# A change to a kernel

A Trainium2 kernel in Tile. Each change is traced through the code before it is run; then its result is given, and at the end why.

## The inputs

From the reference program:

~~~python
D_MODEL = 1024
BATCH = 1
SEQ = 512
DEPTH = 1
CHUNK = 64
Q_BLOCK = 128
EPS = 1e-6
DN_HEADS = 8
DN_DK = 128
DN_DV = 128
DN_CONV = 4
MLA_HEADS = 8
MLA_NOPE = 128
MLA_ROPE = 64
MLA_DV = 128
MLA_KV_RANK = 256
ROPE_THETA = 10000.0
D_FF = 2816
FFN_CONV = 3
DN_QK = DN_HEADS * DN_DK
DN_V = DN_HEADS * DN_DV
MLA_QD = MLA_HEADS * (MLA_NOPE + MLA_ROPE)
MLA_VD = MLA_HEADS * MLA_DV
IN_SPLITS = (DN_QK, DN_QK, DN_V, DN_V, DN_HEADS, DN_HEADS, MLA_QD, MLA_KV_RANK, MLA_ROPE, D_MODEL, D_MODEL)
D_IN = DN_QK * 2 + DN_V * 2 + DN_HEADS * 2 + MLA_QD + MLA_KV_RANK + MLA_ROPE + 2 * D_MODEL
PLE_DIM = 256
BRANCH_WIDTH = D_MODEL // 2
N_BRANCH = 4
SG_BLOCK = 128
SG_GROUPS = 4
SG_WIDTH = BRANCH_WIDTH
GLA_HEADS = 4
GLA_DK = 64
GLA_DV = BRANCH_WIDTH // GLA_HEADS
GLA_RANK = 16
GLA_TAU = 16.0
ATT_HEADS = 8
ATT_HD = BRANCH_WIDTH // ATT_HEADS
ATT_BAND = 9
MAX_REL = 256
REL_TABLE = CHUNK + MAX_REL
CONV_WIDTH = BRANCH_WIDTH
CONV_K = 31
D_FF_2 = 4 * D_MODEL
def setup_inputs(seed=0):
    out = dict(first_inputs(seed))
    for name, value in second_inputs(seed + 1).items():
        if name != "x":
            out[name + "_2"] = value
    return out
def setup_inputs(seed=0):
    import zlib
    import numpy as np
    out = dict(_drawn_inputs(seed))
    spreads = {}
    factors = {'norm1_w': 8.0,
     'dn_norm_w': 8.0,
     'mla_kv_norm_w': 8.0,
     'mla_w_uk': 3.143,
     'mla_q_norm_w': 8.0,
     'mla_k_norm_w': 8.0,
     'norm2_w': 7.398,
     'ffn_conv_b': 26.603,
     'sg_ln_g_2': 35.832,
     'sg_ln_b_2': 64.0,
     'gla_b_a_2': 16.563,
     'gla_norm_g_2': 31.984,
     'conv_dw_b_2': 70.896,
     'conv_ln_g_2': 200.0,
     'conv_ln_b_2': 200.0,
     'b_gate_2': 51.735,
     'norm3_g_2': 200.0,
     'b_ple_gate_2': 200.0,
     'norm1_g_2': 5.079,
     'sg_b_2': 25.296,
     'gla_w_a2_2': 4.927,
     'att_rel_bias_2': 31.533,
     'norm2_g_2': 8.0,
     'p_2': 8.0,
     'w_ple_gate_2': 8.0,
     'w_ple_2': 8.0}
    for name, (base, spread) in spreads.items():
        noise = np.random.default_rng([zlib.crc32(name.encode()), seed]).standard_normal(out[name].shape)
        drawn = base * np.exp(spread * noise) if base else spread * noise
        out[name] = __import__('jax').numpy.asarray(drawn.astype(out[name].dtype))
    for name, factor in factors.items():
        out[name] = (out[name] * factor).astype(out[name].dtype)
    return out
~~~

## The kernel

This version passes the check below. Parts that the changes do not touch are left out, as marked.

~~~python
from contextlib import ExitStack
import numpy as np
import concourse.bass as bass
import concourse.tile as tile
from concourse import mybir
F32 = mybir.dt.float32
F32R = mybir.dt.float32r
I32 = mybir.dt.int32
AF = mybir.ActivationFunctionType
ALU = mybir.AluOpType
AX = mybir.AxisListType
P = 128
T = 512
D = 1024
KD = 8
EPS = 1e-6
# ... lines 17 to 24 left out
VO = {}
# ... lines 26 to 48 left out
DNAMES = {_n for _n, _ in DCONSTS}
# ... lines 50 to 52 left out
def constants():
# ... lines 54 to 71 left out
    for h in range(2):
        for kind in range(2):
            for p in range(4):
                sel[64 + kind * 8 + 2 * p + h, h * 8 + kind * 4 + p] = 1.0
# ... lines 76 to 91 left out
def layout(i):
# ... lines 93 to 121 left out
    a["vecs"] = np.ascontiguousarray(np.concatenate([parts[n] for n, _ in VECS], axis=1))
# ... lines 123 to 129 left out
    a["w_dn"] = wtiles(w[:, :4096])
# ... lines 131 to 168 left out
def merge(*lists):
    items = []
    for pri, l in enumerate(lists):
        lo, hi, l = l if isinstance(l, tuple) else (0.0, 0.9 if pri == 0 else 1.0, l)
        for i, f in enumerate(l):
            items.append((lo + (hi - lo) * (i + 0.5) / len(l), pri, i, f))
    items.sort(key=lambda t: t[:3])
    for it in items:
        it[3]()
# ... lines 178 to 180 left out
def _body(ctx, tc, A):
    nc = tc.nc
    PS = bass.MemoryType.PSUM
    def pool(name, bufs=1, space=None, side="left"):
        if space is None:
            return tc.tile_pool(name=name, bufs=bufs, side=side, reuse_waits="tile")
        return tc.tile_pool(name=name, bufs=bufs, space=space, reuse_waits="tile")
# ... lines 188 to 201 left out
    def V(name, i=0, n=1):
        o, _ = VO[name]
# ... lines 204 to 206 left out
    before, group = [], []
# ... lines 208 to 212 left out
    def actf(func, **kw):
        if func not in (AF.Ln, AF.Exp):
            i = nc.scalar.activation(func=func, **kw)
            after(i, group)
            before.append(i)
            table[0] = None
            return i
        if table[0] is None:
            table[0] = tc.keep_in_program_order(nc.scalar.preload_act_table_set("natural_log_exp_and_others"))
            after(table[0], before)
            before.clear()
            group.clear()
        i = nc.scalar.activation(func=func, **kw)
        after(i, [table[0]])
        group.append(i)
        return i
    def acts(func, **kw):
        i = nc.scalar.activation(func=func, **kw)
        before.append(i)
        table[0] = None
        return i
    def rsqrt(pl, src, n, scale, bias):
# ... lines 235 to 237 left out
        nc.vector.tensor_scalar(out=a, in0=src, scalar1=scale, scalar2=bias, op0=ALU.mult, op1=ALU.add)
# ... lines 239 to 241 left out
        for _ in range(3):
# ... lines 243 to 246 left out
    def split_by(src, s, hi, lo):
        nc.scalar.activation(out=hi, in_=src, func=AF.Copy, scale=s)
        nc.vector.scalar_tensor_tensor(out=lo, in0=src, scalar=s, in1=hi.bitcast(F32), op0=ALU.mult, op1=ALU.subtract)
    def split(src, hi, lo):
        nc.scalar.activation(out=hi, in_=src, func=AF.Copy)
        nc.vector.tensor_tensor(out=lo, in0=src, in1=hi.bitcast(F32), op=ALU.subtract)
    def wload(src, kt, n):
        sp = SP[0]
        raw = sp.tile([P, CH], F32, tag="raw", name="raw", bufs=2)
        hi = sp.tile([P, CH], F32R, tag="hi", name="hi")
        lo = sp.tile([P, CH], F32R, tag="lo", name="lo")
        m = kt * n
        nc.sync.dma_start(out=raw[:, :m].rearrange("p (k c) -> p k c", k=kt), in_=src)
        split(raw[:, :m], hi[:, :m], lo[:, :m])
        return (hi[:, :m].rearrange("p (k c) -> p k c", k=kt), lo[:, :m].rearrange("p (k c) -> p k c", k=kt))
    def mm3(ps, wh, wl, xh, xl, start, stop):
        nc.tensor.matmul(ps, wh, xh, start=start, stop=False)
        nc.tensor.matmul(ps, wh, xl, start=False, stop=False)
        nc.tensor.matmul(ps, wl, xh, start=False, stop=stop)
    PSM = [None]
    def proj(w, xs, kt=KD, m=P, k0=0, ps=None, start=True, stop=True):
        xh, xl = xs
        wh, wl = w if isinstance(w, tuple) else wload(w, kt, m)
        if ps is None:
            ps = PSM[0].tile([P, T], F32, tag="mm", name="mm")
        o = ps if m == P else ps[:m]
        for k in range(kt):
            mm3(o, wh[:, k], wl[:, k], xh[:, k0 + k], xl[:, k0 + k],
                start and k == 0, stop and k == kt - 1)
        return ps
    def ada_steps(pl):
# ... lines 278 to 280 left out
        def one(j):
            if j % 4 == 0:
                st["am"] = pl.tile([P, 4, 2], F32, tag="am", name="am", bufs=2)
            for jj in (j, j + 1):
                for q in range(2):
                    raw = pl.tile([P, T], F32, tag="adraw", name="adraw", bufs=2)
                    qs = slice(q * T, q * T + T)
                    nc.sync.dma_start(out=raw, in_=A["w_adaT"][8 + jj][:, qs])
                    nc.vector.tensor_tensor_reduce(out=raw, in0=raw, in1=cb[:, qs], scale=1.0, scalar=0.0,
                                                   op0=ALU.mult, op1=ALU.add, accum_out=st["am"][:, jj % 4, q:q + 1])
            if j % 4 == 2:
                o = mod[:, 14 + j:18 + j]
                nc.vector.tensor_tensor(out=o, in0=st["am"][:, :, 0], in1=st["am"][:, :, 1], op=ALU.add)
                nc.vector.tensor_tensor(out=o, in0=o, in1=V("b_ada", 14 + j, 4), op=ALU.add)
        st = {}
        return [lambda j=j: one(j) for j in range(0, 32, 2)]
    def rms_rstd(pl, pst, src, kt, n, eps_ap):
        ps = pst.tile([P, T], F32, tag="st", name="stps")
        acc = None
        for k in range(kt):
            sq = pl.tile([P, T], F32, tag="sq", name="sq", bufs=2)
            nc.scalar.activation(out=sq, in_=src(k), func=AF.Square)
# ... lines 303 to 318 left out
    PSM[0] = psx.enter_context(pool("psm", 2, PS))
    hp_ = actx.enter_context(pool("hp"))
    H2t = hp_.tile([P, 2, KD, T], F32R, name="H")
    H = (H2t[:, 0], H2t[:, 1])
# ... lines 323 to 325 left out
    PRE = {}
    with pool("st0", 4, PS) as pst, pool("w0", 1) as w0:
# ... lines 328 to 338 left out
        def rows(j, m):
            raw = w0.tile([P, 2, D], F32, tag="ad", name="ad2", bufs=6)
# ... lines 341 to 345 left out
        def cols_(c0, m):
            ps = pst.tile([P, T], F32, tag="st", name="adrow")
            for q in range(2):
                raw = w0.tile([P, 4, T], F32, tag="ad", name="ad4", bufs=6)
# ... lines 350 to 355 left out
            pc = pst.tile([P, T], F32, tag="st", name="adcol")
            for i in range(4):
                nc.tensor.matmul(pc[:, i:i + 1], row[:, i * P:i * P + P], C("ones")[0:1, 0:1], start=True, stop=True)
            nc.vector.tensor_tensor(out=mod[:, m:m + 4], in0=pc[:, 0:4], in1=V("b_ada", m, 4), op=ALU.add)
        def modulate(k0, k1):
            nc.vector.scalar_tensor_tensor(out=s1[:, k0:k1], in0=mod[:, 8 + k0:8 + k1], scalar=1.0,
                                           in1=V("norm1_w", k0, k1 - k0), op0=ALU.add, op1=ALU.mult)
            for k in range(k0, k1):
                nc.scalar.activation(out=X0[:, k], in_=X0[:, k], func=AF.Identity, scale=s1[:, k:k + 1],
                                     bias=mod[:, k:k + 1])
                split(X0[:, k], H[0][:, k], H[1][:, k])
        ss = pst.tile([P, T], F32, tag="st", name="ssx")
        for k in range(KD):
            sq = w0.tile([P, T], F32, tag="sq", name="sq", bufs=3)
            nc.scalar.activation(out=sq, in_=X0[:, k], func=AF.Square)
            nc.tensor.matmul(ss, C("ones"), sq, start=(k == 0), stop=(k == KD - 1))
        rstd = w0.tile([P, T], F32, name="rstd")
        actf(AF.Ln, out=rstd, in_=ss, scale=1.0 / D, bias=eps)
        actf(AF.Exp, out=rstd, in_=rstd, scale=-0.5)
        for k in range(KD):
            nc.vector.tensor_tensor(out=X0[:, k], in0=X0[:, k], in1=rstd, op=ALU.mult)
        cols_(T, 8)
        rows(0, 0)
        rows(2, 2)
        modulate(0, 4)
        cols_(0, 4)
        PRE[8] = wload(A["w_dn"][8], KD, P)
        PRE["misc"] = wload(A["w_misc"], KD, 80)
        for j in range(4, KD, 2):
            rows(j, 8 + j)
            modulate(j, j + 2)
    OA = oap.tile([P, KD, T], F32, tag="oab", name="OA")
    dctx = ExitStack()
    dA = dctx.enter_context(pool("dA"))
# ... lines 390 to 396 stand in the diff
    DC[0] = DCt
    nc.sync.dma_start(out=DCt, in_=A["dconsts"])
    def small(name):
        return dB.tile([P, 8, 4], F32, name=name)
    beta, G, gc, egc, kds = small("beta"), small("G"), small("gc"), small("egc"), small("kds")
    eglA, eglB = small("eglA"), small("eglB")
    al, t1, t2 = small("al"), small("t1"), small("t2")
    ea = dB.tile([P, 4], F32, name="ea")
    bc4 = [P, 8, 4]
    mab = dA.tile([80, T], F32, tag="cacc", name="mab", bufs=2)
    def misc():
        mps = proj(PRE.pop("misc"), H, m=80)
        nc.scalar.activation(out=krraw, in_=mps[0:64], func=AF.Copy)
        nc.scalar.activation(out=mab[64:80], in_=mps[64:80], func=AF.Copy)
    def ab():
        aps = ppre.tile([P, T], F32, tag="pre", name="aps")
        selap = C("sel")
        for c in range(8):
            for h in range(2):
# ... lines 416 to 430 left out
    def decay():
        gps = ppre.tile([P, T], F32, tag="pre", name="gps")
        Gf = G.rearrange("p c e -> p (c e)")
        for n, lh in enumerate(("trit", "bdones", "onesA", "onesB")):
            nc.tensor.matmul(gps[:, n * 32:n * 32 + 32], C(lh), Gf, start=True, stop=True)
        def gv(n):
            return gps[:, n * 32:n * 32 + 32].rearrange("p (c e) -> p c e", e=4)
        nc.vector.tensor_copy(out=gc, in_=gv(0))
        actf(AF.Exp, out=egc, in_=gc)
        nc.vector.tensor_tensor(out=t1, in0=gv(1), in1=gc, op=ALU.subtract)
        actf(AF.Exp, out=kds, in_=t1)
        actf(AF.Exp, out=eglA, in_=gv(2))
        actf(AF.Exp, out=eglB, in_=gv(3))
    tri_b = C("tri").unsqueeze(1).to_broadcast([P, 8, 64])
    trin_b = C("trin").unsqueeze(1).to_broadcast([P, 8, 64])
    ATT = [dB.tile([P, 4, P], F32, name=f"att{n}") for n in range(4)]
    for t in ATT:
        nc.gpsimd.memset(t, 0.0)
    Cl16 = dA.tile([P, 4, P], F32, name="Cl16")
    Cl32 = dA.tile([P, 4, P], F32, name="Cl32")
    nc.gpsimd.memset(Cl16, 0.0)
# ... lines 452 to 459 stand in the diff
            nc.vector.scalar_tensor_tensor(out=acc[:, s:], in0=ps[:, :T - s], scalar=V("dn_conv", widx * 4 + 3 - s),
                                           in1=acc[:, s:], op0=ALU.mult, op1=ALU.add)
# ... lines 462 to 487 stand in the diff
            ssp = pst.tile([P, T], F32, tag="st", name="ssp")
            for s in range(4):
                kind, h = divmod(s, 2)
                sq = dA.tile([P, 8, 64], F32, tag="dsq", name="dsq", bufs=2)
                nc.scalar.activation(out=sq, in_=st["KQ"][:, :, s], func=AF.Square)
                for c in range(8):
                    nc.tensor.matmul(ssp[64 * h:64 * h + 64, kind * 8 + c:kind * 8 + c + 1], sq[:, c],
                                     C("ones", 0, 1), start=True, stop=True)
            a, r = rsqrt(dB, ssp[:, 0:16], 16, 1.0, EPS)
            rq = dB.tile([P, 8], F32, tag="rq", name="rq", bufs=2)
            egq = dB.tile([P, 8], F32, tag="egq", name="egq", bufs=2)
            rki = dB.tile([P, 8], F32, tag="rki", name="rki")
            bp = dB.tile([P, 8], F32, tag="bp", name="bp")
            kdp = dB.tile([P, 8], F32, tag="kdp", name="kdp")
            nc.vector.tensor_tensor(out=bp, in0=r[:, 0:8], in1=r[:, 0:8], op=ALU.mult)
            nc.vector.tensor_tensor(out=bp, in0=bp, in1=beta[:, :, p], op=ALU.mult)
            nc.vector.tensor_tensor(out=st["E"], in0=st["E"], in1=bp.unsqueeze(2).to_broadcast(bc), op=ALU.mult)
# ... lines 505 to 509 left out
        def estep():
            GT = dA.tile([P, 8, 64], F32, tag="dsq", name="GT", bufs=2)
            nc.vector.tensor_tensor(out=GT, in0=tri_b, in1=G[:, :, p].unsqueeze(2).to_broadcast(bc), op=ALU.mult)
            gb = pst.tile([P, T], F32, tag="st", name="gb")
            nc.tensor.matmul(gb, C("bdones"), GT.rearrange("p c t -> p (c t)"), start=True, stop=True)
            E = dA.tile([P, 8, 64], F32, tag="E", name="E")
# ... lines 516 to 521 left out
            st["kd"], st["ut"], st["wt"], st["U"], st["X"], st["kp"], st["vt"] = [], [], [], [], [], [], []
        def kkstep(b):
            KQ, E, Cc = st["KQ"], st["E"], st["C"]
            kk = ppre.tile([P, 4, P], F32, tag="pre", name="kk")
            for c4 in range(4):
                c = 4 * b + c4
                for h in range(2):
                    nc.tensor.matmul(kk[64 * h:64 * h + 64, c4].rearrange("p (a t) -> p a t", a=2),
                                     KQ[:, c, h], KQ[:, c, h::2], start=True, stop=True)
            cs = slice(4 * b, 4 * b + 4)
            at = ATT[(2 * p + b) % 4]
            nc.vector.tensor_tensor(out=Cc[:, cs], in0=kk[:, :, 0:64], in1=E[:, cs], op=ALU.mult)
            for h in range(2):
                r0 = 64 * h
                nc.vector.tensor_tensor(out=at[r0:r0 + 64, :, r0:r0 + 64], in0=kk[r0:r0 + 64, :, 64:128],
                                        in1=E[r0:r0 + 64, cs], op=ALU.mult)
            scr = A["scr"][p]
            for h in range(2):
                for q4 in range(4):
                    r0 = h * 64 + q4 * 16
                    q0 = (h * 4 + q4) * 8 + 4 * b
                    nc.sync.dma_start(out=scr[0, q0:q0 + 4].rearrange("c j i -> j c i"),
                                      in_=Cc[r0:r0 + 16, cs, q4 * 16:q4 * 16 + 16])
        def tk(b):
            tp = ppre.tile([P, 4, P], F32, tag="pre", name="tpk")
            for c4 in range(4):
                nc.tensor.transpose(tp[:, c4], st["KQ"][:, 4 * b + c4, 0:2].rearrange("p h t -> p (h t)"), C("ident"))
            kp = dA.tile([P, 4, P], F32, tag="kp", name="kp", bufs=2)
            kd = dB.tile([P, 4, P], F32, tag="kd", name="kd", bufs=3)
            nc.vector.tensor_tensor(out=kp, in0=tp, in1=egc[:, 4 * b:4 * b + 4, p].unsqueeze(2).to_broadcast([P, 4, P]),
                                    op=ALU.mult)
            for c4 in range(4):
                nc.scalar.activation(out=kd[:, c4], in_=tp[:, c4], func=AF.Copy, scale=st["kdp"][:, 4 * b + c4:4 * b + c4 + 1])
            st["kp"].append(kp)
            st["kd"].append(kd)
        def tv(b):
            tp = ppre.tile([P, 4, P], F32, tag="pre", name="tpv")
            for c4 in range(4):
                nc.tensor.transpose(tp[:, c4], st["vf"][:, 4 * b + c4].rearrange("p h t -> p (h t)"), C("ident"))
            vt = dA.tile([P, 4, P], F32, tag="vt", name="vt", bufs=2)
            nc.vector.tensor_tensor(out=vt, in0=tp, in1=st["rki"][:, 4 * b:4 * b + 4].unsqueeze(2).to_broadcast([P, 4, P]),
                                    op=ALU.mult)
            st["vt"].append(vt)
        def load_bk():
# ... lines 566 to 569 left out
        def subst(ks):
            BK, UK = st["BK"], st["UK"]
            for k in ks:
                w = 16 - k
                TK = dA.tile([64, 256], F32, tag="TK", name="TK")
                tk = TK[:, :k * w].rearrange("p (a b) -> p a b", a=k)
                nc.vector.tensor_tensor(out=tk, in0=BK[:, 0:k, k:k + 1].to_broadcast([64, k, w]),
                                        in1=UK[:, k:k + 1, k:16].to_broadcast([64, k, w]), op=ALU.mult)
                nc.vector.tensor_tensor(out=UK[:, 0:k, k:16], in0=UK[:, 0:k, k:16], in1=tk, op=ALU.subtract)
        def wback():
# ... lines 580 to 585 left out
            for b in range(2):
# ... lines 587 to 598 left out
                st["U"].append(U)
                st["X"].append(Xb)
        def bdmm(lh, rh):
            pp = ppre.tile([P, 4, P], F32, tag="pre", name="pp")
            for c4 in range(4):
                nc.tensor.matmul(pp[:, c4], lh[:, c4], rh[:, c4], start=True, stop=True)
            return pp
        def lvl_steps(b):
            cs = slice(4 * b, 4 * b + 4)
            t = {}
            def s0():
                Cc = st["C"]
                for g in range(4):
                    r0 = 32 * g
                    i0 = (r0 % 64) + 16
                    nc.scalar.activation(out=Cl16[r0:r0 + 16, :, r0 + 16:r0 + 32], in_=Cc[r0:r0 + 16, cs, i0:i0 + 16],
                                         func=AF.Copy)
                for h in range(2):
                    r0 = 64 * h
                    nc.scalar.activation(out=Cl32[r0:r0 + 32, :, r0 + 32:r0 + 64], in_=Cc[r0:r0 + 32, cs, 32:64],
                                         func=AF.Copy)
                t["P"] = dA.tile([P, 4, P], F32, tag="Pb", name="Pb")
                pp = bdmm(Cl16, st["X"][b])
                nc.scalar.activation(out=t["P"], in_=pp, func=AF.Copy)
            def s1():
                Xb = st["X"][b]
                pp = bdmm(st["U"][b], t["P"])
                nc.vector.tensor_tensor(out=Xb, in0=Xb, in1=pp, op=ALU.subtract)
            def s2():
                U = st["U"][b]
                pp = bdmm(t["P"], U)
                nc.vector.tensor_tensor(out=U, in0=U, in1=pp, op=ALU.subtract)
            def s3():
                t["P"] = dA.tile([P, 4, P], F32, tag="Pb", name="Pb2")
                pp = bdmm(Cl32, st["X"][b])
                nc.scalar.activation(out=t["P"], in_=pp, func=AF.Copy)
            def s5():
                pp = bdmm(st["U"][b], st["vt"][b])
                ut = dB.tile([P, 4, P], F32, tag="ut", name="ut", bufs=3)
                nc.scalar.activation(out=ut, in_=pp, func=AF.Copy)
                st["ut"].append(ut)
            def s6():
                pp = bdmm(st["kp"][b], st["U"][b])
                wt = dB.tile([P, 4, P], F32, tag="wt", name="wt", bufs=3)
                nc.scalar.activation(out=wt, in_=pp, func=AF.Copy)
                st["wt"].append(wt)
# ... lines 645 to 655 stand in the diff
            b, c4 = divmod(c, 4)
            if c == 0:
                st["o"] = dB.tile([P, 8, P], F32, tag="o", name="o")
                st["ss"] = dB.tile([P, 8], F32, tag="os", name="os", bufs=2)
# ... lines 660 to 675 stand in the diff
            o, vn, S = st["o"], st["vn"], st.get("S")
            if c < 7:
                Sn = dB.tile([P, 2, P], F32, tag="S", name="S", bufs=2)
                for h in range(2):
                    ss = psS.tile([P, P], F32, tag="S", name="ss")
                    nc.tensor.matmul(ss, st["kd"][b][64 * h:64 * h + 64, c4], vn[64 * h:64 * h + 64],
                                     start=True, stop=True)
                    if c == 0:
                        nc.vector.tensor_copy(out=Sn[:, h], in_=ss)
                    else:
                        egl = (eglA, eglB)[h]
# ... lines 687 to 693 stand in the diff
                nc.vector.scalar_tensor_tensor(out=o[:, c], in0=pc[:, 1], scalar=st["egq"][:, c:c + 1], in1=o[:, c],
                                               op0=ALU.mult, op1=ALU.add)
            junk = dB.tile([P, P], F32, tag="junk", name="junk")
            nc.scalar.activation(out=junk, in_=o[:, c], func=AF.Square, accum_out=st["ss"][:, c:c + 1])
        def post():
# ... lines 699 to 706 stand in the diff
                    sl = slice(256 * b, 256 * b + 256)
                    nc.vector.scalar_tensor_tensor(
# ... lines 709 to 728 stand in the diff
        g0 = [misc, ab, decay] if t == 0 else []
        if 1 <= t <= 4:
            pr, l0, l1 = pre_steps(t - 1)
        pj = proj_steps(t) if t < 4 else gate_steps("w_gdn", range(4 * (t - 4), 4 * (t - 4) + 4), GT4, g_alloc)
        if t >= 2:
# ... lines 734 to 741 stand in the diff
    PI = 3.1415925
    yg = rctx.enter_context(pool("yg2", 1, side="right"))
    mctx = ExitStack()
    def ya_step(m):
        yp = proj(A["w_out_dn"][m], (OAs[:, 0], OAs[:, 1]))
        g = GT4[m // 4][:, m % 4]
        nc.vector.scalar_tensor_tensor(out=g, in0=g, scalar=1.0, in1=yp, op0=ALU.add, op1=ALU.mult)
    mpx = ExitStack()
    pst = mpx.enter_context(pool("mst", 1, PS))
    psc = mpx.enter_context(pool("psc", 2, PS))
    ptp = mpx.enter_context(pool("ptp", 1, PS))
    pov = mpx.enter_context(pool("pov", 1, PS))
    m1 = mctx.enter_context(pool("m1"))
    ckh = m1.tile([P, 2, T], F32R, name="ckh")
    ckl = m1.tile([P, 2, T], F32R, name="ckl")
    cosT = m1.tile([P, T], F32, name="cosT")
    sinT = m1.tile([P, T], F32, name="sinT")
# ... lines 759 to 761 left out
    def rope(raw, wn, wsn, dst, pl):
# ... lines 763 to 766 left out
        nc.vector.scalar_tensor_tensor(out=dst, in0=raw, scalar=V(wn), in1=cosT, op0=ALU.mult, op1=ALU.mult)
        nc.vector.scalar_tensor_tensor(out=sw, in0=sw, scalar=V(wsn), in1=sinT, op0=ALU.mult, op1=ALU.mult)
        nc.vector.tensor_tensor(out=dst, in0=dst, in1=sw, op=ALU.add)
    with pool("m0") as m0:
# ... lines 771 to 787 left out
        for m in range(2):
            ps = proj(A["w_ckv"][m], H)
# ... lines 790 to 807 left out
    VT2 = kqp.tile([P, 2, 4, 2, P], F32, tag="KQ", name="VT2")
    MS = [dict() for _ in range(4)]
    def BLOCKS(sc, tr, pv):
        return [(sc, 0), (sc, 1), (tr, 0), (pv, 0), (tr, 1), (sc, 2), (pv, 1), (tr, 2), (sc, 3), (pv, 2), (tr, 3), (pv, 3)]
    def stageA(h):
        hp, hh = divmod(h, 2)
        st = MS[hp]
        rr = slice(64 * hh, 64 * hh + 64)
        def vstep():
            wh, wl = wload(A["w_uv"][hp], 2, 256)
            VT = VT2[:, hp % 2]
            for th in range(2):
                ps = PSM[0].tile([P, 2, 256], F32, tag="mm", name="vps")
# ... lines 821 to 829 left out
        def qrstep():
            qrr = m2.tile([P, T], F32, tag="qrr", name="qrr", bufs=1)
            ps = proj(A["w_qr"][hp], H)
# ... lines 833 to 846 left out
        def qstep():
            qps = proj(A["w_qn"][h], H)
            sq = squares(qps)
            nc.vector.tensor_tensor(out=sq[rr], in0=sq[rr], in1=st["qsq"][rr], op=ALU.add)
            s_ = pst.tile([P, T], F32, tag="st", name="mst")
# ... lines 852 to 860 left out
        def kstep():
            kps = proj(A["w_uk"][h], (ckh, ckl), kt=2)
            sq = squares(kps)
            nc.vector.tensor_tensor(out=sq[0:64], in0=sq[0:64], in1=ksq[0:64], op=ALU.add)
            s_ = pst.tile([P, T], F32, tag="st", name="mst")
# ... lines 866 to 874 left out
    def stageB(h):
        hp, hh = divmod(h, 2)
        st = MS[hp]
        rr = slice(64 * hh, 64 * hh + 64)
        def scores(qb):
# ... lines 880 to 884 left out
            mm3(sc[:, :W], qh[:, qs], ql[:, qs], kh[:, :W], kl[:, :W], True, False)
# ... lines 886 to 899 left out
        def trans(qb):
            N = P * (qb + 1)
            pm = st["pm", qb]
            tp = ptp.tile([P, T], F32, tag="tp", name="tp")
            for kb in range(qb + 1):
                nc.tensor.transpose(tp[:, kb * P:kb * P + P], pm[:, kb * P:kb * P + P], C("ident"))
            pT = m2.tile([P, T], F32, tag="pT", name="pT")
            nc.scalar.activation(out=pT[:, :N], in_=tp[:, :N], func=AF.Copy)
# ... lines 908 to 921 left out
    def gml(m):
        gp = proj(A["w_gml"][m], H)
        sgs[m] = yg.tile([P, T], F32, tag="sg", name="sg", bufs=3)
        acts(func=AF.Tanh, out=sgs[m], in_=gp, scale=0.5)
    for t in range(9):
# ... lines 927 to 931 left out
        merge(sb, sa, yf)
    mpx.close()
    mctx.close()
    with pool("mx") as mx_:
# ... lines 936 to 939 left out
        def yb(m):
            yp = proj(A["w_out_mla"][m], (OBs[:, 0], OBs[:, 1]))
# ... lines 942 to 966 left out
            ps = pst.tile([P, T], F32, tag="st", name="nps")
# ... lines 968 to 972 left out
        def xsplit(dst, k, g):
            nc.scalar.activation(out=dst[:, 0, k], in_=X[:, k], func=AF.Copy, scale=g)
            nc.vector.scalar_tensor_tensor(out=dst[:, 1, k], in0=X[:, k], scalar=g, in1=dst[:, 0, k].bitcast(F32),
# ... lines 976 to 983 left out
        for m in range(8):
            ps = proj(A["w_o"][m], (MXs[:, 0], MXs[:, 1]))
# ... lines 986 to 989 left out
    psm = PSM[0]
# ... lines 991 to 995 left out
    with pool("f2", 2) as f2, pool("fst", 1, PS) as pst:
        H2 = hx.tile([P, 2, KD, T], F32R, tag="H", name="H2")
# ... lines 998 to 1001 left out
        for q in range(2):
            wh, wl = wload(A["w_ple"][4 * q:4 * q + 4].rearrange("m p k c -> p m k c"), 8, P)
            for m4 in range(4):
                ps = psm.tile([P, T], F32, tag="mm", name="plps")
                for k in range(2):
                    mm3(ps, wh[:, 2 * m4 + k], wl[:, 2 * m4 + k], PTs[:, 0, k], PTs[:, 1, k], k == 0, k == 1)
# ... lines 1008 to 1018 left out
        with pool("f1") as f1:
            FF = f1.tile([P, 2, 22, T], F32R, name="FF")
            for f in range(22):
                pa = proj(A["ffn_up"][f], (H2h, H2l))
# ... lines 1023 to 1028 left out
                pv = proj(A["ffn_up"][22 + f], (H2h, H2l))
                nc.vector.tensor_tensor(out=fa, in0=pv, in1=fa, op=ALU.mult)
                split(fa, FF[:, 0, f], FF[:, 1, f])
            XU = hx.tile([P, 2, KD, T], F32R, tag="H", name="XU")
            acc = norm_new()
            for m in range(8):
                ps = None
                for k0, k1 in ((0, 8), (8, 15), (15, 22)):
                    ps = proj(A["ffn_down"][m][:, k0:k1], (FF[:, 0], FF[:, 1]), kt=k1 - k0, k0=k0, ps=ps,
# ... lines 1038 to 1046 left out
    XN_ = (XN[:, 0], XN[:, 1])
    XU_ = (XU[:, 0], XU[:, 1])
    MG = x1p.tile([P, KD, T], F32, name="MG")
    sgp = bctx.enter_context(pool("sgp", 2))
    def tok_steps(w, dst_fn):
        ws = {}
        def one(hf, tb):
            if tb == 0:
                ws[hf] = [wload(w[hf][:, 4 * q:4 * q + 4], 4, 256) for q in range(2)]
            ps = psm.tile([P, T], F32, tag="mm", name="tps")
            ts = slice(tb * P, tb * P + P)
            o_ = ps[:, :256]
            for k in range(KD):
                wh, wl = ws[hf][k // 4]
                xh, xl = XN[:, 0, k, ts], XN[:, 1, k, ts]
                nc.tensor.matmul(o_, xh, wh[:, k % 4], start=(k == 0), stop=False)
                nc.tensor.matmul(o_, xh, wl[:, k % 4], start=False, stop=False)
                nc.tensor.matmul(o_, xl, wh[:, k % 4], start=False, stop=(k == KD - 1))
            dst_fn(tb, slice(hf * 256, hf * 256 + 256), o_)
        return [lambda hf=hf, tb=tb: one(hf, tb) for hf in range(2) for tb in range(4)]
    def branch_steps(n, Y, last=None):
        def one(m):
            gp = proj(A["w_ga4"][n, m], XN_)
            sg = sgp.tile([P, T], F32, tag="sg", name="bsg")
            acts(AF.Tanh, out=sg, in_=gp, scale=0.5, bias=hs[:, n * 8 + m:n * 8 + m + 1])
            yp = proj(A["w_br"][n, m], Y(), kt=4)
            if n == 0:
                nc.vector.scalar_tensor_tensor(out=MG[:, m], in0=sg, scalar=1.0, in1=yp, op0=ALU.add, op1=ALU.mult)
            else:
                nc.vector.scalar_tensor_tensor(out=sg, in0=sg, scalar=1.0, in1=yp, op0=ALU.add, op1=ALU.mult)
                nc.vector.tensor_tensor(out=MG[:, m], in0=MG[:, m], in1=sg, op=ALU.add)
            if last is not None:
                last(m)
        return [lambda m=m: one(m) for m in range(8)]
# ... lines 1081 to 1089 left out
    pst = cpx.enter_context(pool("cst", 1, PS))
# ... lines 1091 to 1094 left out
    def conf_proj(m):
        raw = m < 2
        src = XU_ if raw else XN_
        gp = proj(A["w_cg"][m], src)
        sg = sgp.tile([P, T], F32, tag="sg", name="csg")
        if raw:
            nc.vector.tensor_tensor(out=sg, in0=gp, in1=rstd1, op=ALU.mult)
            acts(AF.Tanh, out=sg, in_=sg, scale=0.5)
        else:
            acts(AF.Tanh, out=sg, in_=gp, scale=0.5)
        ap_ = proj(A["w_ca"][m], src)
# ... lines 1106 to 1116 left out
    def conv(m, r):
        for s in r:
# ... lines 1119 to 1121 left out
            if s == r[0]:
                tc.keep_in_program_order(i)
    def xn_steps():
        def one(k):
            h = ca.tile([P, T], F32, tag="nh", name="nh", bufs=2)
            nc.vector.scalar_tensor_tensor(out=h, in0=X[:, k], scalar=V("n1g", k), in1=rstd1, op0=ALU.mult, op1=ALU.mult)
            split(h, XN[:, 0, k], XN[:, 1, k])
        return [lambda k=k: one(k) for k in range(KD)]
# ... lines 1130 to 1137 left out
    def yad(i):
        if YAD[0] is None:
            YAD[0] = hx.tile([P, 2, 2, 4, T], F32R, tag="H", name="YAD")
# ... lines 1141 to 1143 left out
    dpx = ExitStack()
    dst = dpx.enter_context(pool("dst", 1, PS))
# ... lines 1146 to 1156 left out
    def su(m):
        ps = proj(A["w_su"][m], XN_)
        acts(AF.Gelu_apprx_tanh, out=u[:, m], in_=ps)
    mvs = sa.tile([P, 4, 2], F32, name="mvs")
    def sln():
# ... lines 1162 to 1165 left out
        _, r = rsqrt(sa, mvs[:, :, 1], 4, 1.0, EPS)
# ... lines 1167 to 1171 left out
    def smix(g):
        Y = yad(0)
        ps = dst.tile([P, T], F32, tag="st", name="mxp")
# ... lines 1175 to 1185 left out
    merge(dense, conv_list[:13])
    dpx.close()
# ... lines 1188 to 1199 left out
    def g_a():
        ps = proj(A["w_ga"], XN_, m=16)
        nc.scalar.activation(out=gar, in_=ps[0:16], func=AF.Copy)
    def g_k(m):
        ps = proj(A["w_gk"][m], XN_)
        nc.scalar.activation(out=kg[:, m], in_=ps, func=AF.Copy)
    def g_q(m):
        ps = proj(A["w_gq"][m], XN_)
# ... lines 1208 to 1211 left out
        ps = pst.tile([P, T], F32, tag="st", name="cps")
# ... lines 1213 to 1235 left out
    merge(glap + br0[0:4], conv_list[13:])
# ... lines 1237 to 1241 left out
    gst = gpx.enter_context(pool("gst", 2, PS))
# ... lines 1243 to 1246 left out
    def g_pre(m):
        ps = gst.tile([P, T], F32, tag="st", name="zps")
# ... lines 1249 to 1268 left out
    def g_tr(m):
        za = gst_[m]["za"]
        kdt = gs.tile([P, 4, P], F32, tag="zb", name="kdt", bufs=2)
        tp = gst.tile([P, 4, P], F32, tag="st", name="tpg")
        for tb in range(4):
            nc.tensor.transpose(tp[:, tb], za[:, tb * P:tb * P + P], C("ident"))
        nc.scalar.activation(out=kdt, in_=tp, func=AF.Copy)
# ... lines 1276 to 1293 left out
        op_ = gst.tile([P, 4, P], F32, tag="st", name="ogp")
# ... lines 1295 to 1302 left out
    def g_norm():
        _, r = rsqrt(gs, ost.rearrange("p a h -> p (a h)"), 16, 1.0 / 128, EPS)
# ... lines 1305 to 1309 left out
    def g_r(h):
        rg = gs.tile([P, T], F32, tag="rg", name="rg", bufs=1)
        ps = proj(A["w_gr"][h], XN_)
# ... lines 1313 to 1315 left out
    def g_fin(h):
        YB = YBs[0]
        rg = gst_[0]["rg"]
        tp = gst.tile([P, 4, P], F32, tag="st", name="tpo2")
        for tb in range(4):
            nc.tensor.transpose(tp[:, tb], og[:, tb, h * P:h * P + P], C("ident"))
        t = gs.tile([P, T], F32, tag="za", name="got", bufs=2)
        nc.vector.scalar_tensor_tensor(out=t, in0=tp.rearrange("p a b -> p (a b)"), scalar=V("gng", h),
# ... lines 1324 to 1331 left out
    merge(scan[0], br0[4:8], cfin[:2])
    merge(scan[1], cfin[2:], avt)
# ... lines 1334 to 1337 left out
    merge([g_norm] + [f for h in range(4) for f in (lambda h=h: g_r(h), lambda h=h: g_fin(h))], br3[0:3])
# ... lines 1339 to 1346 left out
    bsc = bpx.enter_context(pool("bsc", 2, PS))
    btp = bpx.enter_context(pool("btp", 1, PS))
    bpo = bpx.enter_context(pool("bpo", 1, PS))
    YC = ycp.tile([P, 2, 4, T], F32R, name="YC")
    QK = {}
    def qk(hp, kind):
        ps = proj(A["w_aq" if kind == 0 else "w_ak"][hp], XN_)
        sc = 0.125 if kind == 0 else 1.0
        ts = [ba.tile([P, T], F32R, tag=f"qk{kind}{i}", name=f"qk{kind}{i}", bufs=2) for i in range(2)]
        if kind == 1:
            kls = [ba.tile([P, T], F32R, tag=f"kl{i}", name=f"kl{i}", bufs=2) for i in range(2)]
        for i, t in enumerate(ts):
            hi, ot = slice(64 * i, 64 * i + 64), slice(64 - 64 * i, 128 - 64 * i)
            nc.scalar.activation(out=t[hi], in_=ps[hi], func=AF.Copy, scale=sc)
            if kind == 1:
                nc.scalar.activation(out=t[ot], in_=ps[hi], func=AF.Copy)
                nc.gpsimd.memset(kls[i][ot].bitcast(F32), 0.0)
            nc.vector.scalar_tensor_tensor(out=t[ot] if kind == 0 else kls[i][hi], in0=ps[hi], scalar=sc,
                                           in1=t[hi].bitcast(F32), op0=ALU.mult, op1=ALU.subtract)
        QK[hp, kind] = ts if kind == 0 else ts + kls
    bst_ = {}
    def bhead(hp, hh):
        h = 2 * hp + hh
        rr = slice(64 * hh, 64 * hh + 64)
        st = {}
# ... lines 1372 to 1394 left out
        def trans(qb):
            N = P * (qb + 1)
            s_ = st["s", qb]
            tp = btp.tile([P, T], F32, tag="tp", name="btp")
            for kb in range(qb + 1):
                nc.tensor.transpose(tp[:, kb * P:kb * P + P], s_[:, kb * P:kb * P + P], C("ident"))
            pT = ba.tile([P, T], F32, tag="pT", name="bpT", bufs=2)
            nc.scalar.activation(out=pT[:, :N], in_=tp[:, :N], func=AF.Copy)
# ... lines 1403 to 1421 left out
    merge(band, br3[3:] + branch_steps(1, lambda: (YB[:, 0], YB[:, 1])))
# ... lines 1423 to 1431 left out
    HN = hx.tile([P, 2, KD, T], F32R, tag="H", name="HN")
    acc = norm_new()
    for m in range(8):
        ps = proj(A["w_out2"][m], (MS[:, 0], MS[:, 1]))
# ... lines 1436 to 1441 left out
    with pool("lp", 1) as lp, pool("lp2", 2) as lp2, pool("hst", 2, PS) as pst:
# ... lines 1443 to 1445 left out
        with pool("hp3", 1) as hp3:
            for half in range(2):
                F2 = hp3.tile([P, 2, 16, T], F32R, tag="F2", name="F2")
                for f in range(16):
                    ps = proj(A["w_ff1"][16 * half + f], (HN[:, 0], HN[:, 1]))
# ... lines 1451 to 1454 left out
                if half == 1:
                    HG = hx.tile([P, 2, KD, T], F32R, tag="H", name="HG")
                    acc = norm_new()
                for m in range(8):
                    ps = None
                    for q in range(2):
                        k0 = 16 * half + 8 * q
                        ps = proj(A["w_ff2"][m][:, k0:k0 + 8], (F2[:, 0], F2[:, 1]), k0=8 * q, ps=ps,
# ... lines 1463 to 1472 left out
        def gate(m, gp, sl):
            w = sl.stop - sl.start
            sg = lp2.tile([P, T], F32, tag="sg", name="psg")[:, :w]
            nc.vector.tensor_tensor(out=sg, in0=gp, in1=r3[:, sl], op=ALU.mult)
# ... lines 1477 to 1485 left out
            ps = pst.tile([P, T], F32, tag="st", name="nps")[:, :w]
# ... lines 1487 to 1489 left out
        def final_out(sl, ks):
            w = sl.stop - sl.start
            t = lp2.tile([P, FO, w], F32, tag="fo", name="fo", bufs=4)
            for i, k in enumerate(ks):
                nc.vector.scalar_tensor_tensor(out=t[:, i], in0=X[:, k, sl], scalar=V("fg", k), in1=rstd[:, sl],
                                               op0=ALU.mult, op1=ALU.mult)
            nc.sync.dma_start(out=A["out"][:, ks.start:ks.stop, sl], in_=t[:, :len(ks)])
        FO = 2
        halves = [slice(0, T // 2), slice(T // 2, T)]
        for m in range(7):
            ple(m, gate(m, proj(A["w_pg"][m], (HG[:, 0], HG[:, 1])), slice(0, T)), slice(0, T))
        wh, wl = wload(A["w_pg"][7], KD, P)
        gps = []
        for sl in halves:
            gp = psm.tile([P, T], F32, tag="mm", name="gph")[:, :T // 2]
            for k in range(KD):
                mm3(gp, wh[:, k], wl[:, k], HG[:, 0, k, sl], HG[:, 1, k, sl], k == 0, k == KD - 1)
            gps.append(gp)
# ... lines 1508 to 1516 left out
def kernel(**inputs):
# ... lines 1518 to 1520 left out
    arrays, A = {}, {}
    for name, a in layout({k: np.asarray(v) for k, v in inputs.items()}).items():
        arrays[f"in_{name}"] = a
        A[name] = nc.dram_tensor(f"in_{name}", a.shape, mybir.dt.from_np(a.dtype), kind="ExternalInput").ap()
    A["scr"] = nc.dram_tensor("scr", (4, 3, 64, 16, 16), F32, kind="Internal").ap()
    A["toep"] = nc.dram_tensor("toep", (8, P, T), F32, kind="Internal").ap()
    A["ple"] = nc.dram_tensor("ple", (P, KD, T), F32, kind="Internal").ap()
    A["out"] = nc.dram_tensor("out_0_dram", (P, KD, T), F32, kind="ExternalOutput").ap()
# ... lines 1529 to 1533 left out
~~~

## The check

Each version is built for the chip and then run in the instruction-level simulator with its race detector on. The run must end, and the outputs must be finite and agree with the reference within bounds. A version can fail by a data race, a semaphore race, a deadlock, NaN or inf, wrong values, a read of memory that it has not written, or a refusal by the build. The simulator fills memory that was never written with NaN and refuses most reads of bytes that still belong to an earlier tile. Tile gives a tile its slot at its first write; tiles of one tag take their slots in the order in which the code first writes them, while other ready work may be reordered; a deadlock over slots is found when the kernel is built. The race detector takes semaphore waits and drains, with what follows from them, as order. Queue order serves between TensorE's matmuls and transposes, except in the row-tile case below; on another engine it does not order a compute instruction's write after an earlier compute instruction's read, whatever the distance. It also counts as data races, when nothing orders them, two engines on one PSUM bank and 32-partition quadrant, reads included; two matmuls from different row tiles of one tiling mode into one bank and quadrant; and two Pool instructions in which different Q7 cores both read or both write the same 16 partitions, the cores being counted from each operand's start partition. A wait on an engine's compute instruction covers its earlier compute instructions. Most reads of SBUF or PSUM bytes last written under another tensor's name are refused, padding included.

## Change 1, to the kernel above

~~~diff
--- before.py
+++ after.py
@@ -390,7 +390,7 @@
     dB = dctx.enter_context(pool("dB"))
     dpx = ExitStack()
     pst = dpx.enter_context(pool("pst", 1, PS))
-    ppre = dpx.enter_context(pool("ppre", 1, PS))
+    ppre = dpx.enter_context(pool("ppre", 2, PS))
     pch = dpx.enter_context(pool("pch", 1, PS))
     psS = dpx.enter_context(pool("psS", 2, PS))
     DCt = dA.tile([P, NDCST], F32, name="DC")
@@ -452,8 +452,17 @@
     nc.gpsimd.memset(Cl32, 0.0)
     ST = [dict() for _ in range(4)]
     bc = [P, 8, 64]
-    def conv_silu(widx, dst):
-        ps = proj(PRE.pop(widx, A["w_dn"][widx]), H)
+    def k_steps(src, done):
+        st = {}
+        def one(k):
+            if k == 0:
+                st["w"] = src if isinstance(src, tuple) else wload(src, KD, P)
+                st["ps"] = PSM[0].tile([P, T], F32, tag="mm", name="mm")
+            mm3(st["ps"], st["w"][0][:, k], st["w"][1][:, k], H[0][:, k], H[1][:, k], k == 0, k == KD - 1)
+            if k == KD - 1:
+                done(st["ps"])
+        return [lambda k=k: one(k) for k in range(KD)]
+    def conv_silu(widx, dst, ps):
         acc = dA.tile([P, T], F32, tag="cacc", name="cacc", bufs=2)
         nc.scalar.activation(out=acc, in_=ps, func=AF.Copy, scale=V("dn_conv", widx * 4 + 3))
         for s in range(1, 4):
@@ -462,26 +471,29 @@
         acts(func=AF.Silu, out=dst, in_=acc.rearrange("p (c t) -> p c t", t=64))
     def proj_steps(p):
         st = ST[p]
-        def one(kind, h):
+        def one(kind, h, ps):
             if "KQ" not in st:
                 st["KQ"] = kqp.tile([P, 8, 4, 64], F32, tag="KQ", name="KQ")
             if kind == 2 and "vf" not in st:
                 st["vf"] = dA.tile([P, 8, 2, 64], F32, tag="vf", name="vf", bufs=2)
             if kind == 0:
-                conv_silu(8 + 2 * p + h, st["KQ"][:, :, h])
+                conv_silu(8 + 2 * p + h, st["KQ"][:, :, h], ps)
             elif kind == 1:
-                conv_silu(2 * p + h, st["KQ"][:, :, 2 + h])
+                conv_silu(2 * p + h, st["KQ"][:, :, 2 + h], ps)
             else:
-                conv_silu(16 + 2 * p + h, st["vf"][:, :, h])
-        return [lambda kind=kind, h=h: one(kind, h) for kind in range(3) for h in range(2)]
+                conv_silu(16 + 2 * p + h, st["vf"][:, :, h], ps)
+        def tile_steps(kind, h):
+            w = (8, 0, 16)[kind] + 2 * p + h
+            done = lambda ps: one(kind, h, ps)
+            return k_steps(PRE.pop(w, A["w_dn"][w]), done)
+        return [tile_steps(kind, h) for kind in range(3) for h in range(2)]
     def z_steps(p):
         st = ST[p]
-        def one(h):
+        def one(h, zps):
             zs = dB.tile([P, T], F32, tag=f"zs{h}", name=f"zs{h}")
-            zps = proj(A["w_dn"][24 + 2 * p + h], H)
             acts(func=AF.Silu, out=zs, in_=zps)
             st[f"zs{h}"] = zs
-        return [lambda h=h: one(h) for h in range(2)]
+        return [k_steps(A["w_dn"][24 + 2 * p + h], lambda ps, h=h: one(h, ps)) for h in range(2)]
     def pre_steps(p):
         st = ST[p]
         def sums():
@@ -645,11 +657,39 @@
             return [s0, s1, s2, s3, s2, s5, s6]
         def gap():
             pass
-        early = ([estep, sums] + [lambda b=b: kkstep(b) for b in range(2)] + [load_bk]
-                 + [lambda f=f, b=b: f(b) for b in range(2) for f in (tk, tv)]
-                 + [lambda ks=ks: subst(ks) for ks in (range(15, 11, -1), range(11, 8, -1), range(8, 4, -1), range(4, 0, -1))]
-                 + [wback])
-        return early, lvl_steps(0), lvl_steps(1)
+        sub = [lambda ks=ks: subst(ks) for ks in (range(15, 11, -1), range(11, 8, -1), range(8, 4, -1), range(4, 0, -1))]
+        early = [(0, estep), (1, sums), (2, lambda: kkstep(0)), (3, lambda: kkstep(1)), (3, load_bk),
+                 (5, lambda: tk(0)), (5, lambda: tv(0)), (6, lambda: tk(1)), (6, lambda: tv(1)),
+                 (4, sub[0]), (5, sub[1]), (6, sub[2]), (7, sub[3]), (8, wback)]
+        def lvl(b, i0):
+            return [(i0 + d, f) for d, f in zip((0, 1, 1, 2, 3, 4, 4), lvl_steps(b))]
+        return early, lvl(0, 10), lvl(1, 0)
+    def in_slots(pj, *lists):
+        steps = [f for l in pj for f in l]
+        n = len(steps)
+        slots = [[] for _ in range(16)]
+        for l in lists:
+            for i, f in l:
+                slots[i].append(f)
+        at = 0
+        for i, s in enumerate(slots):
+            for f in s:
+                f()
+            end = (i + 1) * n // 16
+            for f in steps[at:end]:
+                f()
+            at = end
+    pinned = []
+    def pin(on):
+        if on:
+            for n in ("matmul", "transpose"):
+                f = getattr(nc.tensor, n)
+                pinned.append((n, f))
+                setattr(nc.tensor, n, lambda *a, f=f, **k: tc.keep_in_program_order(f(*a, **k)))
+        else:
+            for n, f in pinned:
+                setattr(nc.tensor, n, f)
+            pinned.clear()
     def chain_steps(p):
         st = ST[p]
         def state(c):
@@ -660,16 +700,16 @@
                 st["vn"] = st["ut"][0][:, 0]
                 return
             S = st["S"]
-            pw = pch.tile([P, P], F32, tag="c1", name="pw")
+            pc = pch.tile([P, 3, P], F32, tag="c2", name="pc")
+            for h in range(2):
+                nc.tensor.matmul(pc[64 * h:64 * h + 64, 1], st["KQ"][:, c, 2 + h], S[:, h], start=True, stop=True)
+            pw = pc[:, 2]
             for h in range(2):
                 nc.tensor.matmul(pw[64 * h:64 * h + 64], st["wt"][b][:, c4, 64 * h:64 * h + 64], S[:, h],
                                  start=True, stop=True)
             vn = dB.tile([P, P], F32, tag="vn", name="vn", bufs=2)
             nc.vector.tensor_tensor(out=vn, in0=st["ut"][b][:, c4], in1=pw, op=ALU.subtract)
             st["vn"] = vn
-            pc = pch.tile([P, 2, P], F32, tag="c2", name="pc")
-            for h in range(2):
-                nc.tensor.matmul(pc[64 * h:64 * h + 64, 1], st["KQ"][:, c, 2 + h], S[:, h], start=True, stop=True)
             st["pc"] = pc
         def update(c):
             b, c4 = divmod(c, 4)
@@ -687,7 +727,7 @@
                         nc.vector.scalar_tensor_tensor(out=Sn[:, h], in0=S[:, h], scalar=egl[:, c, p:p + 1],
                                                        in1=ss, op0=ALU.mult, op1=ALU.add)
                 st["S"] = Sn
-            pc = st["pc"] if c else pch.tile([P, 2, P], F32, tag="c2", name="pc")
+            pc = st["pc"] if c else pch.tile([P, 3, P], F32, tag="c2", name="pc")
             nc.tensor.matmul(pc[:, 0], ATT[(2 * p + b) % 4][:, c4], vn, start=True, stop=True)
             nc.scalar.activation(out=o[:, c], in_=pc[:, 0], func=AF.Copy, scale=st["rq"][:, c:c + 1])
             if c > 0:
@@ -699,8 +739,10 @@
             o, os = st["o"], st["ss"]
             _, r = rsqrt(dB, os, 8, 1.0 / 128, EPS)
             nc.vector.tensor_tensor(out=o, in0=o, in1=r.unsqueeze(2).to_broadcast([P, 8, P]), op=ALU.mult)
+        def turn():
+            o = st["o"]
             for b in range(2):
-                tp = pch.tile([P, 4, P], F32, tag="c2", name="tpo")
+                tp = ppre.tile([P, 4, P], F32, tag="pre", name="tpo")
                 for c4 in range(4):
                     nc.tensor.transpose(tp[:, c4], o[:, 4 * b + c4], C("ident"))
                 for h in range(2):
@@ -709,20 +751,22 @@
                         out=OA[:, 2 * p + h, sl].rearrange("p (c t) -> p c t", t=64), in0=tp[:, :, 64 * h:64 * h + 64],
                         scalar=V("dn_nw"), in1=st[f"zs{h}"][:, sl].rearrange("p (c t) -> p c t", t=64),
                         op0=ALU.mult, op1=ALU.mult)
-        return [lambda f=f, c=c: f(c) for c in range(8) for f in (state, update)] + [post]
+        def begin():
+            state(0)
+            update(0)
+        return [begin] + [lambda f=f, c=c: f(c) for c in range(1, 8) for f in (state, update)] + [post, turn]
     GT4 = []
     def gate_steps(wg, ms, tiles, alloc):
-        def one(m):
+        def one(m, gp):
             if m % 4 == 0:
                 tiles.append(alloc())
-            gp = proj(A[wg][m], H)
             acts(func=AF.Tanh, out=tiles[m // 4][:, m % 4], in_=gp, scale=0.5)
-        return [lambda m=m: one(m) for m in ms]
+        return [k_steps(A[wg][m], lambda ps, m=m: one(m, ps)) for m in ms]
     def g_alloc():
         return kqp.tile([P, 4, T], F32, tag="KQ", name="GT4")
     adas = ada_steps(dA)
     NADA = (0, 2, 2, 2, 4, 6)
-    late = []
+    late, turns = [], []
     for t in range(6):
         ch = chain_steps(t - 2) if t >= 2 else []
         pr = l0 = l1 = []
@@ -734,8 +778,17 @@
             pj[2:2] = z_steps(t - 2)
         na = NADA[t]
         ad, adas = adas[:na], adas[na:]
-        merge((0, 0.9, ch), (0, 0.68, pr), (0.7, 1, l0), (0.04, 0.27, late), pj, (0, 0.5, ad), (0, 0.6, g0))
+        if t == 0:
+            merge([lambda l=l: [f() for f in l] for l in pj], (0, 0.6, g0))
+        else:
+            if t == 1:
+                pin(True)
+            in_slots(pj, turns, [(min(i, 14), f) for i, f in enumerate(ch[:-1])], late, pr, l0,
+                     [(1 + i, f) for i, f in enumerate(ad)])
+            turns = [(0, ch[-1])] if ch else []
         late = l1
+    pin(False)
+    turns[0][1]()
     dpx.close()
     dctx.close()
     OB = oap.tile([P, KD, T], F32, tag="oab", name="OB")
~~~

### Trace

1. Hunks in order.
 - `ppre` goes from 1 to 2 buffers (tag `pre`).
 - `k_steps` cuts a projection into eight steps holding one `mm` tile. `conv_silu` now receives `ps`.
 - `proj_steps`, `z_steps` and `gate_steps` return lists of lists.
 - `pre_steps` returns (slot, step) pairs. `in_slots` places them over 16 slots, and `pin` wraps `matmul` and `transpose`.
 - Chain: tag `c1` goes and `pw` becomes `pc[:, 2]` of a [P,3,P] tile. `post` is split into `post` and `turn`, with `tpo` in `ppre`. `state(0)` and `update(0)` merge into `begin`.
 - Loop: `merge` stays for t=0, slots serve t=1..5, and `turns` carries a turn over to the next t.

2. PSUM space. Before: psm 2, pst 1, ppre 1, pch 2 (c1, c2), psS 2 = 8 banks. After: 2+1+2+1+2 = 8. `pc` is 3·128·4 = 1536 B, inside a 2 KiB bank. It fits exactly.

3. Does sharing one bank between `pw` and the two output columns damage data or race? Every matmul there is a lone `start=True, stop=True` group. The Trainium skill's PSUM page says such a first matmul clears bits, not data, so `pc[:, 1]` survives the writes of `pw` and `pc[:, 0]`. All of them contract over 128 partitions, so no row tiles differ.

4. Bank conflicts inside `pc`. VectorE reads `pw` to make `vn`, and the PE write of `pc[:, 0]` takes `vn` as operand, so it follows that read. ScalarE reads `pc[:, 0]` into `o[:, c]`. VectorE then reads `pc[:, 1]` with `in1=o[:, c]`, so it waits for ScalarE. For c=0 `vn` is `ut[0][:, 0]`, only column 0 is written, and the `if c > 0` read is skipped, so nothing unwritten is read. The next `pc` has one slot and its first write follows release of the old one, whose accessors all come earlier in the code.

5. t=0. `merge` puts the six tiles at 0.075, 0.225, 0.375, 0.525... and `g0` at 0.1, 0.3, 0.5. The order is tile 0, misc, tile 1, ab, tile 2, decay, tile 3. `mab` shares `cacc` (2 buffers): acc0, mab, acc1 are written, and `ab` is placed before acc2. The old positions (0.083, 0.1, 0.25, 0.3, 0.417) give the same sequence. `PRE.pop(8, ...)` now happens when the list is made, and `k_steps` accepts the tuple.

6. Step counts. t=1: 6·8 = 48 steps, 3 a slot. t=2,3: 8·8 = 64, 4 a slot. t=4,5: (4+2)·8 = 48. The last slot ends at `16*n//16 = n`, so no step is lost. Chain: `begin` 0, s1 1, u1 2, ... u3 6, s4 7, ... s7 13, u7 14, post 15 clamped to 14 and appended after u7. adas: 0+2+2+2+4+6 = 16, all of them, at slots up to 6.

7. Could a slotted order reuse a tile before its last reader, which would make a slot cycle with the PE pinned? `kd` has 3 buffers. At t, slot 5, `tk(0)` takes a third slot while the chain's two are live; the one freed had its last use in update(6) of t-1. At slot 6 `tk(1)` needs the chain's `kd[0]`, last read by update(3), also slot 6. The call lists `ch` before `pr`, so update(3) is emitted first. This is the tightest spot, and the list order closes it.

8. `ut` and `wt`, 3 buffers each. The b=0 tiles come at slot 14 of t, the b=1 tiles at slot 4 of t+1. state(1) at slot 1 reads `wt[0]`, and state(4) at slot 7 reads index 1, already appended. At slot 14 the two chain tiles may be live and a third is free. Good for both tags.

9. `kp` and `vt`, 2 buffers each. The late s5 and s6 run at slot 4; new tiles start at slot 5. U and X: late finishes at 4, `wback` is at 8, and lvl(0) runs 10 to 14. `Pb`, `Cl16` and `Cl32` are used only in 0–4 and 10–14. Does `estep` replace `C` before late s0 reads it? Lines 516 to 521 are left out, but `late` precedes `pr` in slot 0, so the read is emitted first in any case.

10. Scratch path: kkstep(0) slot 2, kkstep(1) then load_bk in slot 3, sub[0..3] at 4, 5, 6, 7, wback 8. Each reader follows its writer in the code. The lines of `load_bk` are left out, but its order after both kksteps is unchanged.

11. `o` has one buffer. turn(p) runs at slot 0 of the next t. `turns` is the first list, so its transposes precede `begin`, where the new `o` is created. `zs0` and `zs1` have one buffer each: z tiles are steps 16 to 31 of `pj`, so the next write comes after turn's read in slot 0. turn(3) runs after the loop and before `dpx.close()`, with its z tile made at t=5.

12. `KQ`: at t the tiles of t, t-1 and t-2 are live. `turn` does not touch KQ, so carrying it over does not lengthen any. GT4 at t=4 and 5 stands where KQ[4] and KQ[5] would. The buffer count is left out; the peak is the old three. `rq` and `egq` (2 buffers): `sums` at slot 1 replaces those of p-2, last used at t-1. ATT indices at t: written (2t-2)%4 and (2t-1)%4, read (2t-4)%4 and (2t-3)%4, disjoint.

13. Can pinning deadlock? Steps 7 to 12 find no tile whose reader follows its slot's next claimant in the code. Tiles of one tag are first written in code order, so the earliest unscheduled instruction always has its inputs and slot. An `mm` tile held for eight steps is met by no other PSM user for t≥1, since misc is at t=0. `gb` and `ssp` share `st` at slots 0 and 1, and gb's reader is in estep. Holding PE order therefore adds no cycle.

14. The wrapper. `lambda *a, f=f, **k` binds f per name, and `keep_in_program_order` already returns its instruction for `table[0]`. Whether `nc.tensor` accepts `setattr` is not shown; nothing printed forbids it. It stays a residual doubt, as does a `transpose` that would call `matmul` inside and mark one instruction twice.

15. State tiles. `S` has 2 buffers: update(c) reads the old and writes the new. The `ss` matmuls with 64-row operands each own a psS tile, so different row tiles do not share a live bank, and a reuse waits for the VectorE reader.

16. Weighing. No certain fault appears. The riskiest new access is `tk(1)` claiming `kd` in slot 6, closed by `ch` standing before `pr` in `in_slots(pj, turns, ..., late, pr, l0, ...)`; next is `begin` claiming `o`, closed by `turns` coming first. What remains is the attribute patch and the omitted tag counts. The forecast is that the version should build, run and agree with the reference.

Verdict before the run: it passes the check (chance of passing: 85 in 100).

### Result

The version passed the check. It also gave the right result on a Trainium2 chip.

## Why change 1 passed

A near version failed with a data race:

~~~text
PsumBankConflict: PSUM bank conflict (core 0): PE WRITE(ss_1124) and the earlier PE WRITE(ss_1124) both use PSUM bank 7, partitions 0-31, and nothing orders them: the earlier instruction is PE instruction #458 and engine PE is only synchronized with PE instructions through #435. PSUM collision: two Tensor Engine matmuls from different row tiles (stationary operands at SBUF partitions 0 and 64, tiling mode 64x128) write the same PSUM bank quadrant (partitions 0-127 and 0-127) without ordering. The PE array runs different row tiles of one tiling mode concurrently; on trn2 this is NRT error 1004 (PSUM_COLLISION) at 4 or more fp32 columns per matmul and silently wrong sums at 1-2 columns.
[cut]
~~~

From that version to this one:

~~~diff
--- before.py
+++ after.py
@@ -393,5 +393,5 @@
     ppre = dpx.enter_context(pool("ppre", 2, PS))
     pch = dpx.enter_context(pool("pch", 1, PS))
-    psS = dpx.enter_context(pool("psS", 1, PS))
+    psS = dpx.enter_context(pool("psS", 2, PS))
     DCt = dA.tile([P, NDCST], F32, name="DC")
     DC[0] = DCt
@@ -701,5 +701,8 @@
                 return
             S = st["S"]
-            pw = pch.tile([P, P], F32, tag="c1", name="pw")
+            pc = pch.tile([P, 3, P], F32, tag="c2", name="pc")
+            for h in range(2):
+                nc.tensor.matmul(pc[64 * h:64 * h + 64, 1], st["KQ"][:, c, 2 + h], S[:, h], start=True, stop=True)
+            pw = pc[:, 2]
             for h in range(2):
                 nc.tensor.matmul(pw[64 * h:64 * h + 64], st["wt"][b][:, c4, 64 * h:64 * h + 64], S[:, h],
@@ -708,7 +711,4 @@
             nc.vector.tensor_tensor(out=vn, in0=st["ut"][b][:, c4], in1=pw, op=ALU.subtract)
             st["vn"] = vn
-            pc = pch.tile([P, 2, P], F32, tag="c2", name="pc")
-            for h in range(2):
-                nc.tensor.matmul(pc[64 * h:64 * h + 64, 1], st["KQ"][:, c, 2 + h], S[:, h], start=True, stop=True)
             st["pc"] = pc
         def update(c):
@@ -717,17 +717,16 @@
             if c < 7:
                 Sn = dB.tile([P, 2, P], F32, tag="S", name="S", bufs=2)
-                ss = psS.tile([P, 2, P], F32, tag="S", name="ss")
                 for h in range(2):
-                    nc.tensor.matmul(ss[:, h], st["kd"][b][64 * h:64 * h + 64, c4], vn[64 * h:64 * h + 64],
+                    ss = psS.tile([P, P], F32, tag="S", name="ss")
+                    nc.tensor.matmul(ss, st["kd"][b][64 * h:64 * h + 64, c4], vn[64 * h:64 * h + 64],
                                      start=True, stop=True)
-                if c == 0:
-                    nc.vector.tensor_copy(out=Sn, in_=ss)
-                else:
-                    for h in range(2):
+                    if c == 0:
+                        nc.vector.tensor_copy(out=Sn[:, h], in_=ss)
+                    else:
                         egl = (eglA, eglB)[h]
                         nc.vector.scalar_tensor_tensor(out=Sn[:, h], in0=S[:, h], scalar=egl[:, c, p:p + 1],
-                                                       in1=ss[:, h], op0=ALU.mult, op1=ALU.add)
+                                                       in1=ss, op0=ALU.mult, op1=ALU.add)
                 st["S"] = Sn
-            pc = st["pc"] if c else pch.tile([P, 2, P], F32, tag="c2", name="pc")
+            pc = st["pc"] if c else pch.tile([P, 3, P], F32, tag="c2", name="pc")
             nc.tensor.matmul(pc[:, 0], ATT[(2 * p + b) % 4][:, c4], vn, start=True, stop=True)
             nc.scalar.activation(out=o[:, c], in_=pc[:, 0], func=AF.Copy, scale=st["rq"][:, c:c + 1])
~~~

The easiest place to break is `update`. Its two state matmuls take stationary operands `st["kd"][b][64 * h:64 * h + 64, c4]`, which start at SBUF partitions 0 and 64. They are therefore two row tiles, and each writes all 128 PSUM partitions.

`ss = psS.tile([P, P], F32, tag="S", name="ss")` inside `for h in range(2)`, with `pool("psS", 2, PS)`, gives each row tile its own bank. A bank comes round again only after the VectorE reader of its last `ss`.

The near version made one `ss` of `[P, 2, P]` in a one-buffer pool and wrote `ss[:, h]`. That put both row tiles in one bank at different columns. The message names just that: two PE writes of `ss_1124`, bank 7, operands at partitions 0 and 64, mode 64x128, nothing ordering them.

The deciding rule is in the message and in the Trainium skill's PSUM page: matmuls from different row tiles of one tiling mode may not write one bank and quadrant at the same time, and queue order does not help.

The second bank is paid for by folding `pw` into `pc[:, 2]`, which removes tag `c1`. The total is 2+1+2+1+2 = 8 banks. Those `pc` matmuls contract over all 128 partitions, so they are not different row tiles.

The trace in hindsight. The forecast was right. Step 15 decided it: each 64-row matmul "own[s] a psS tile". Step 2's eight banks and step 3's full-row contraction hold too.

Step 16 ranks other places as riskiest and does not name this one.

Step 7 holds as well. Of three rotating `kd` buffers, `tk(0)` at t takes the one of the b=1 tile of pair t-3, last read by update(6) of t-1, and `tk(1)` takes the one of the chain's b=0 tile, last read by update(3) of t.

Steps 10 and 12 lean on left-out lines (`load_bk`, the KQ count), and step 14 on unseen builder behaviour. The pass settles the doubt about `setattr`, the double marking and the omitted counts for this build.

To carry over. When a change repacks PSUM tiles to save a bank, list the matmuls whose stationary operands start at different partitions with fewer than 128 rows, and check that no two such row tiles write one bank and quadrant unordered. Separate columns do not protect them.
